# A change to a kernel

A Trainium2 kernel in Tile. Each change is traced through the code before it is run; then its result is given, and at the end why.

## The inputs

From the reference program:

~~~python
D_MODEL = 2048
BATCH = 1
SEQ = 256
DEPTH = 2
GRID_W = 64
CTX_LEN = 256
N_MIXERS = 3
HEAD_DIM = 128
N_HEADS = D_MODEL // HEAD_DIM
N_KV_HEADS = 4
GQA_GROUP = N_HEADS // N_KV_HEADS
Q_BLOCK = 128
ROPE_THETA = 10000.0
D_FF = -(-8 * D_MODEL // (3 * 256)) * 256
HYENA_EMB = 33
HYENA_ORDER = 64
HYENA_FAST_DECAY = 0.3
HYENA_SLOW_DECAY = 1.5
HYENA_TARGET = 1e-2
N_MOD = 6
NORM_EPS = 1e-6
F32 = jnp.float32
kernel_name = 'hybrid_hyena_shortconv_gqa_dit_trunk'
_drawn_inputs = setup_inputs
def setup_inputs(seed: int = 0) -> dict:
    key = jax.random.key(seed)
    n_a = len(range(0, DEPTH, N_MIXERS))
    n_b = len(range(1, DEPTH, N_MIXERS))
    n_c = len(range(2, DEPTH, N_MIXERS))
    keys = iter(jax.random.split(key, 40))
    def nrm(shape, scale):
        return jax.random.normal(next(keys), shape, F32) * scale
    d, f = D_MODEL, D_FF
    qkv_cols = (N_HEADS + 2 * N_KV_HEADS) * HEAD_DIM
    return {
        'x': nrm((BATCH, SEQ, d), 1.0),
        'c': nrm((BATCH, d), 1.0),
        'ctx': nrm((BATCH, CTX_LEN, d), 1.0),
        'c_ctx': nrm((d,), 1.0),
        'norm1_g': 1.0 + nrm((DEPTH, d), 0.02),
        'norm2_g': 1.0 + nrm((DEPTH, d), 0.02),
        'w_mod': nrm((DEPTH, d, N_MOD * d), 0.5 * d ** -0.5),
        'b_mod': nrm((DEPTH, N_MOD * d), 0.02),
        'ffn_w_gate': nrm((DEPTH, d, f), d ** -0.5),
        'ffn_w_up': nrm((DEPTH, d, f), d ** -0.5),
        'ffn_w_down': nrm((DEPTH, f, d), f ** -0.5),
        'hy_w_in': nrm((n_a, d, 3 * d), d ** -0.5),
        'hy_b_in': nrm((n_a, 3 * d), 0.02),
        'hy_short_w': nrm((n_a, 3, 3 * d), 3 ** -0.5),
        'hy_short_b': nrm((n_a, 3 * d), 0.02),
        'hy_f_w1': nrm((n_a, HYENA_EMB, HYENA_ORDER), HYENA_EMB ** -0.5),
        'hy_f_b1': nrm((n_a, HYENA_ORDER), 0.1),
        'hy_f_w2': nrm((n_a, HYENA_ORDER, HYENA_ORDER), HYENA_ORDER ** -0.5),
        'hy_f_b2': nrm((n_a, HYENA_ORDER), 0.1),
        'hy_f_w3': nrm((n_a, HYENA_ORDER, HYENA_ORDER), HYENA_ORDER ** -0.5),
        'hy_f_b3': nrm((n_a, HYENA_ORDER), 0.1),
        'hy_f_w4': nrm((n_a, HYENA_ORDER, 2 * d), 0.01),
        'hy_f_freq': 1.0 + nrm((n_a, HYENA_ORDER), 0.02),
        'hy_skip': nrm((n_a, d), 1.0),
        'hy_w_out': nrm((n_a, d, d), d ** -0.5),
        'hy_b_out': nrm((n_a, d), 0.02),
        'sc_w_in': nrm((n_b, d, 3 * d), d ** -0.5),
        'sc_conv_w': nrm((n_b, 3, d), 3 ** -0.5),
        'sc_w_out': nrm((n_b, d, d), d ** -0.5),
        'at_w_qkv': nrm((n_c, d, qkv_cols), d ** -0.5),
        'at_q_g': 1.0 + nrm((n_c, HEAD_DIM), 0.02),
        'at_k_g': 1.0 + nrm((n_c, HEAD_DIM), 0.02),
        'at_w_o': nrm((n_c, d, d), d ** -0.5),
        'final_g': 1.0 + nrm((d,), 0.02),
    }
def setup_inputs(seed=0):
    import zlib
    import numpy as np
    out = dict(_drawn_inputs(seed))
    spreads = {}
    factors = {'norm1_g': 2.882,
     'norm2_g': 6.739,
     'hy_b_in': 3.446,
     'hy_short_b': 3.93,
     'hy_f_b1': 3.921,
     'hy_f_b2': 3.534,
     'hy_f_b3': 2.883,
     'hy_f_freq': 8.0,
     'hy_b_out': 45.847,
     'final_g': 8.09}
    for name, (base, spread) in spreads.items():
        noise = np.random.default_rng([zlib.crc32(name.encode()), seed]).standard_normal(out[name].shape)
        drawn = base * np.exp(spread * noise) if base else spread * noise
        out[name] = jnp.asarray(drawn.astype(out[name].dtype))
    for name, factor in factors.items():
        out[name] = (out[name] * factor).astype(out[name].dtype)
    return out
~~~

## The kernel

This version passes the check below. Parts that the changes do not touch are left out, as marked.

~~~python
import math
from contextlib import ExitStack, nullcontext
import numpy as np
import concourse.bass as bass
import concourse.tile as tile
from concourse import mybir
from concourse.masks import make_identity
from concourse._compat import with_exitstack
F32 = mybir.dt.float32
F32R = mybir.dt.float32r
I32 = mybir.dt.int32
AF = mybir.ActivationFunctionType
ALU = mybir.AluOpType
P = 128
D = 2048
KT = D // P
T = 256
FF = 5632
NFA, NFB = 24, 20
G = 4
EPS = 1e-6
# ... lines 22 to 38 stand in the diff
PI2_1 = 6.28125
PI2_2 = 0.0019350051879882812
PI2_3 = 2.0 * math.pi - PI2_1 - PI2_2
_VEC = [
    ("n1g", 2 * KT), ("n2g", 2 * KT), ("bmod", 2 * 6 * KT), ("hbin", 3 * KT),
    ("hsw", 9 * KT), ("hsb", 3 * KT), ("hbo", KT), ("scw", 3 * KT), ("fg", KT),
]
NV = sum(n for _, n in _VEC)
VOFF = {}
_o = 0
for _n, _c in _VEC:
# ... lines 50 to 64 stand in the diff
    def urgent(n):
        return tc.high_priority(n) if n else nullcontext()
    def nm(s):
        uid[0] += 1
        return f"{s}_{uid[0]}"
    def S(shape, dt=F32, name="s"):
        return slot.tile(shape, dt, tag="slot", name=nm(name))
    def t1(name="t1", dt=F32):
        return tmp.tile([P, T], dt, tag="t1", name=nm(name))
    def t2(name="t2", dt=F32):
        return tmp.tile([P, 512], dt, tag="t2", name=nm(name), bufs=4)
# ... lines 76 to 99 stand in the diff
    ones = cst.tile([P, P], F32, name="ones")
    nc.vector.memset(ones, 1.0)
    ident = cst.tile([P, P], F32, name="ident")
# ... lines 103 to 110 stand in the diff
    NU = 4
    upad = []
    for i in range(NU):
        u = cst.tile([P, T + 2], F32, name=f"upad{i}")
        nc.gpsimd.memset(u, 0.0)
        upad.append(u)
    ucount = [0]
# ... lines 118 to 120 left out
    macc, mval, msc = {}, {}, {}
    for l in range(2):
        for m in range(6):
            macc[l, m] = cst.tile([P, KT, 2], F32, name=f"macc{l}_{m}")
            mval[l, m] = cst.tile([P, KT], F32, name=f"mval{l}_{m}")
# ... lines 126 to 135 left out
    for kb in range(4):
        for m in (1, 0):
            for kt in range(4 * kb, 4 * kb + 4):
                for h in range(2):
                    fin = (kt == 4 * kb + 3 and h == 1)
                    mod_list.append((0, m, kt, h, (4 * kb, 4 * kb + 4) if fin else None))
    for l, ms in ((0, (2,)), (0, (4, 3)), (0, (5,)), (1, (1, 0)), (1, (2,)), (1, (4, 3)), (1, (5,))):
        for kb in range(4):
# ... lines 144 to 148 left out
    def emit_mods(n):
        for _ in range(n):
            if mod_pos[0] >= len(mod_list):
                return
            l, m, kt, h, fin = mod_list[mod_pos[0]]
            mod_pos[0] += 1
            r = rawp.tile([P, 1024], F32, tag="raw", name=nm("mraw"))
            nc.sync.dma_start(out=r, in_=A["wm"][l, m, kt, h])
            nc.vector.scalar_tensor_tensor(
                out=r, in0=r, scalar=1.0, in1=cb[:, h * 1024:(h + 1) * 1024],
                op0=ALU.mult, op1=ALU.mult, accum_out=macc[l, m][:, kt, h:h + 1])
            if fin:
                mod_finish(l, m, *fin)
    def mods_through(n):
        emit_mods(max(0, n - mod_pos[0]))
    mod_end = {(e[0], e[1], e[2] // 4): i + 1 for i, e in enumerate(mod_list)}
    def need_mods(l, m, kb=3):
        mods_through(mod_end[l, m, kb])
    def split(dst_hi, dst_lo, src):
# ... lines 168 to 186 stand in the diff
        emit_mods(n)
    bg = []
    def flush_bg():
        while bg:
            bg.pop(0)()
    def next_chunk():
        i = spos[0]
        spos[0] += 1
        while semit[0] < min(i + LA + 1, len(stream)):
            emit_chunk(semit[0])
            semit[0] += 1
# ... lines 198 to 221 stand in the diff
        for _ in range(3):
# ... lines 223 to 229 stand in the diff
            for i, c in enumerate(cols):
                nc.tensor.matmul(p[:, h:h + 1], c, ones[:, 0:1], start=(i == 0), stop=(i == len(cols) - 1))
# ... lines 232 to 244 stand in the diff
        def fin(raw=False):
            q = ps("pr")
            nc.tensor.matmul(q[:, 0:T], ones, d, start=True, stop=True)
            if raw:
                return q[:, 0:T]
            r = cst.tile([P, T], F32, tag="rstd", name=nm("rstd"), bufs=1)
            nc.scalar.copy(out=r, in_=q[:, 0:T])
            return r
        return fin
    class Acc:
        def __init__(self):
            self.t = None
        def add(self, x4):
            sq = S([P, 4, T], F32, "sq")
            nc.scalar.activation(out=sq, in_=x4, func=AF.Square)
            h = t2("sqh").rearrange("p (a b) -> p a b", a=2)
            nc.vector.tensor_tensor(out=h, in0=sq[:, 0:2, :], in1=sq[:, 2:4, :], op=ALU.add)
            if self.t is None:
                self.t = S([P, 2, T], F32, "ssacc")
# ... lines 264 to 282 stand in the diff
            kt = 4 * kb + j
# ... lines 284 to 312 stand in the diff
    def load_filter(b):
        w4 = S([P, 512], F32, "w4")
        nc.sync.dma_start(out=w4, in_=A["w4"][b])
        sk = tmp.tile([1, 512], F32, tag="t2", name=nm("skip"), bufs=4)
        nc.sync.dma_start(out=sk, in_=A["hy_skip"][0:1, b * 512:(b + 1) * 512])
        w4t.append(w4)
        skt.append(sk)
    def sin_task(i):
        if i == 0:
            st0["h"] = sin_layer(fw1, zT, 0, L_ORD)
        elif i == 1:
            st0["h"] = sin_layer(fw2, st0["h"], 1, L_ORD)
# ... lines 325 to 331 stand in the diff
    x0 = []
    def load_x(kb):
# ... lines 334 to 352 stand in the diff
        nc.sync.dma_start(out=kdt["kd"], in_=A["k_kd"])
        kdt["dec"] = S([P, 2, 512], F32, "dec")
# ... lines 355 to 367 stand in the diff
        kt = S([P, 2, 512], F32, "Kspec")
        for j in range(2):
# ... lines 370 to 376 stand in the diff
        Kb[b].append(kt)
    def load_m():
        r = rawp.tile([P, 1024], F32, tag="raw", name=nm("draw"))
        nc.sync.dma_start(out=r, in_=A["k_m"])
        split(m_hi, m_lo, r)
    def a_task(kb):
        make_a(acts0, kb, x0[kb], st0["r"], 0, True)
    def seq(*steps):
        for s in steps:
            if isinstance(s, int):
# ... lines 387 to 398 stand in the diff
        a_task(kb)
    segs = []
# ... lines 401 to 407 stand in the diff
    def stage1(g):
        def run():
            pss = four_ps()
            lin(pss, a0, 0, KB1, True, True)
            pt = S([P, 4, T], F32, "part")
            for n in range(G):
                nc.scalar.activation(out=pt[:, n, :], in_=pss[n][:, 0:T], func=AF.Identity, bias=V("hbin", g * 4 + n))
            part[g] = pt
        return run
# ... lines 417 to 422 stand in the diff
        need_mods(0, 0, kb)
        a_task(kb)
    segs.insert(len(segs) - len(s1_groups) // 2 + 1, Seg(lambda: bg.append(lambda: late_act(2))))
    segs.append(Seg(lambda: late_act(3)))
    segs.append(Seg(load_m))
    def conv(u, out_ap, w, b_ap):
        c = t1("cv")
        if b_ap is None:
            nc.scalar.activation(out=c, in_=u[:, 1:T + 1], func=AF.Copy, scale=w(1))
# ... lines 432 to 438 left out
    x1c, x0c, vx, vT, Y, Z0 = {}, {}, {}, {}, {}, {}
    def stage2_part(g, dst, hooks={}):
        def run():
            pss = four_ps()
            lin(pss, a0, KB1, KT, True, True, hooks)
            pt = part.pop(g)
            o = S([P, 4, T], F32, "x1c")
            for n in range(G):
                u = next_upad()
                nc.vector.tensor_tensor(out=u[:, 1:T + 1], in0=pss[n][:, 0:T], in1=pt[:, n, :], op=ALU.add)
                hconv(u, o[:, n, :], g * 4 + n)
                if dst is vx:
                    nc.vector.tensor_tensor(out=o[:, n, :], in0=o[:, n, :], in1=x1c[g - 8][:, n, :], op=ALU.mult)
            dst[g % 4] = o
        return run
# ... lines 454 to 464 stand in the diff
    def seg_T(b):
        def run():
            h, l = S([P, 2, 512], F32R, "vTh"), S([P, 2, 512], F32R, "vTl")
            for t in range(2):
                pt = ps("pT")
                for n in range(G):
                    nc.tensor.transpose(out=pt[:, n * P:(n + 1) * P], in_=vx[b][:, n, t * P:(t + 1) * P], identity=ident)
                split(h[:, t, :], l[:, t, :], pt)
            vT[b] = (h, l)
        return run
    def seg_D(b):
        def run():
            h, l = vT.pop(b)
            U = []
            for f in range(4):
                pu = ps("pU")
                which, j = f // 2, f % 2
                for t in range(2):
                    c0 = which * 512 + t * 256 + j * P
                    wh, wl = m_hi[:, c0:c0 + P], m_lo[:, c0:c0 + P]
# ... lines 485 to 491 left out
            for j in range(2):
                for which in range(2):
                    a, c = t2("ym"), t2("yn")
                    k1, k2 = (Kc, Ks) if which == 0 else (Ks, Kc)
# ... lines 496 to 501 left out
    def seg_I(b):
        def run():
            yh, yl = Y.pop(b)
            z = S([P, 4, T], F32, "z")
            for n in range(G):
                pz = ps("pz")
                o = pz[:, 0:T]
                i = 0
                for which in range(2):
                    for j in range(2):
                        c0 = which * 512 + j * 256
                        mh, ml = m_hi[:, c0:c0 + 256], m_lo[:, c0:c0 + 256]
                        wh = yh[which][:, j, n * P:(n + 1) * P]
                        wl = yl[which][:, j, n * P:(n + 1) * P]
                        nc.tensor.matmul(o, wh, mh, start=(i == 0), stop=False)
                        nc.tensor.matmul(o, wh, ml, start=False, stop=False)
# ... lines 518 to 538 stand in the diff
            xt = S([P, 4, T], F32, "xres")
            nc.sync.dma_start(out=xt, in_=A["xT"][:, 4 * kb:4 * kb + 4, :])
            xres.append(xt)
    def bias_xres(ng):
        need_mods(0, 2, ng)
        gb = cst.tile([P, 4], F32, tag="gb", name=nm("gb"), bufs=2)
        nc.vector.tensor_tensor(out=gb, in0=mval[0, 2][:, 4 * ng:4 * ng + 4], in1=V("hbo", 4 * ng, 4), op=ALU.mult)
        for j in range(4):
            xa = xres[ng][:, j, :]
# ... lines 548 to 557 stand in the diff
            self.l, self.key = l, key
            self.sc, self.sh = (1, 0) if first else (4, 3)
            self.first = first
            self.h, self.lo = {}, {}
            self.done = 0
            self.pts = []
            entries[key] = self
        def prep(self, i):
            l, k0, n = self.l, 3 * i, min(3, KD - 3 * i)
            need_mods(l, self.sh, (k0 + n - 1) // 4)
            f = S([P, 3, XW], F32, "xs")[:, 0:n, :]
            for j in range(n):
                kt = k0 + j
                nc.scalar.activation(out=f[:, j, 0:T], in_=xres[kt // 4][:, kt % 4, :], func=AF.Copy,
                                     scale=msc[l, self.sc][:, kt:kt + 1])
            nc.vector.tensor_copy(out=f[:, :, T:XW],
                                  in_=mval[l, self.sh][:, k0:k0 + n].unsqueeze(2).to_broadcast([P, n, XW - T]))
            self.h[i], self.lo[i] = S([P, 3, XW], F32R, "xsh")[:, 0:n, :], S([P, 3, XW], F32R, "xsl")[:, 0:n, :]
            split(self.h[i], self.lo[i], f)
        def after(self, ng):
            while 3 * self.done < KD and PREP <= ng:
# ... lines 579 to 598 stand in the diff
            if i == 0:
                hooks = {HS: self.stats}
            else:
                hooks = {HR: self.stats2}
                for j, kb in enumerate(order[:3 - HR]):
                    hooks[HR + 1 + j] = lambda kb=kb: self.act(kb)
            lin(pss, self.rhs, 0, KD, True, True, hooks, XW)
# ... lines 606 to 608 left out
            pt = S([P, 4, T], F32, "pt")
# ... lines 610 to 618 left out
    def plain_part(rhs, k1):
        pss = four_ps()
        lin(pss, rhs, 0, k1, True, True)
        pt = S([P, 4, T], F32, "pt")
        for n in range(G):
            nc.scalar.copy(out=pt[:, n, :], in_=pss[n][:, 0:T])
        return pt, None
    def combine(o, acc, pc, n):
        pt, col = pc
        if col is None:
            nc.vector.tensor_tensor(out=o, in0=acc, in1=pt[:, n, :], op=ALU.add)
        else:
# ... lines 631 to 645 stand in the diff
            entries[key].after(ng)
        if key == "fin" and ng < 3:
            bg.append(lambda: final_scale(ng))
    def wout_seg(name, ng, ks, rhs, l, gate, key, nk, box, mods):
        k0, k1 = ks
# ... lines 651 to 664 stand in the diff
    segs.append(w0(0, (0, 12)))
    segs.append(Seg(seg_I(3)))
    segs.append(w0(0, (12, 16)))
    for ng in range(1, 4):
        segs.append(w0(ng, (0, 16)))
    def ffn(l, key_in, key_out, mods, mods0, nsplit):
        H, part2 = {}, {}
        en = Entry(l, False, key_in)
        def gu_part(g):
            def run():
                part2[g] = en.group(g, (0, 1) if nsplit > 2 else (2, 3, 0, 1)) if g < 2 else plain_part(en.get, KD)
            return Seg(run, [A["wgu"][l, g, c] for c in range(KD // 2)], mods0 if g > 1 else 0.0)
        def gu(g, k0):
            def run():
                if nsplit > 2 and g == 0:
# ... lines 680 to 700 stand in the diff
        f0 = 0
        for ph, nf in enumerate((NFA, NFB)):
# ... lines 703 to 717 stand in the diff
    ffn(0, "n2_0", "n1_1", MF0, MA, NSPLIT)
    e1 = Entry(1, True, "n1_1")
    gcS, cvS, Z1, psc = {}, {}, {}, {}
    def sc_part(i):
        def run():
            psc[i] = e1.group(i, (2, 3, 0, 1))
        return Seg(run, [A["sw_in"][(4, 8)[i], c] for c in range(KD // 2)], 0.0)
    segs.append(sc_part(0))
    segs.append(sc_part(1))
    def sc_seg(kind, b):
# ... lines 728 to 767 stand in the diff
    ffn(1, "n2_1", "fin", 0.2, 0.0, 2)
    def final_scale(kb):
        for j in range(4):
            xa = xres[kb][:, j, :]
# ... lines 772 to 778 stand in the diff
                nc.vector.tensor_tensor(out=o, in0=xres[kb][:, 2 * c:2 * c + 2, :],
                                        in1=r.unsqueeze(1).to_broadcast([P, 2, T]), op=ALU.mult)
# ... lines 781 to 788 stand in the diff
def _chunks(w):
    k, n = w.shape
    return np.ascontiguousarray(
        w.reshape(k // 256, 2, P, n // 512, 512).transpose(3, 0, 2, 1, 4)).reshape(n // 512, k // 256, P, 1024)
def _cols(v):
    return np.ascontiguousarray(v.reshape(-1, P).T)
def _shape_constants():
# ... lines 796 to 799 left out
    fb = np.linspace(1e-4, bands - 1, bands).astype(f32)[None, :]
# ... lines 801 to 807 left out
    dcol = np.exp(-t.astype(np.float64) * step * 512.0 * np.arange(4)[None, :]).astype(f32)
# ... lines 809 to 812 left out
    kd = np.concatenate([pack(np.cos(np.outer(lag, th))), pack(np.sin(np.outer(lag, th)))], axis=1)
# ... lines 814 to 821 left out
def kernel(**inputs):
# ... lines 823 to 825 left out
    arr = {
# ... lines 827 to 841 left out
        "wgu": np.stack([
            _chunks(np.stack([I["ffn_w_gate"][l].reshape(D, FF // 256, 256),
                              I["ffn_w_up"][l].reshape(D, FF // 256, 256)], axis=2).reshape(D, 2 * FF))
            for l in range(2)]),
        "wd": np.stack([_chunks(I["ffn_w_down"][l]) for l in range(2)]),
        "w4": np.ascontiguousarray(I["hy_f_w4"][0].reshape(L_ORD, 2, 4, 512).transpose(2, 1, 0, 3)).reshape(4, P, 512),
    }
    for k in ("hy_f_w1", "hy_f_w2", "hy_skip"):
        arr[k] = np.ascontiguousarray(I[k])
    arr.update(_shape_constants())
    nc = bacc.Bacc("TRN2", target_bir_lowering=False, num_devices=1)
# ... lines 853 to 859 stand in the diff
    return np.ascontiguousarray(got.transpose(2, 1, 0).reshape(1, T, D))
~~~

## The check

Each version is built for the chip and then run in the instruction-level simulator with its race detector on. The run must end, and the outputs must be finite and agree with the reference within bounds. A version can fail by a data race, a semaphore race, a deadlock, NaN or inf, wrong values, a read of memory that it has not written, or a refusal by the build. The simulator fills memory that was never written with NaN and refuses most reads of bytes that still belong to an earlier tile. Tile gives a tile its slot at its first write; tiles of one tag take their slots in the order in which the code first writes them, while other ready work may be reordered; a deadlock over slots is found when the kernel is built.

## Change 1, to the kernel above

~~~diff
--- before.py
+++ after.py
@@ -22,17 +22,17 @@
 L_EMB = 33
 L_ORD = 64
 KB1 = 8
+NLO = 4
 KD = 8
 NSPLIT = 10
 HM = 0.6
 HMO = 0.8
 PREP = 2
-MF0, MA, ML1 = 0.57, 0.9, 0.66
+NX0 = 0
+MF0, MA, ML1 = 0.62, 0.9, 0.6
 HP = 0
 HS, HR = 2, 1
 HT, HD, HI = 1, 1, 4
-NAT = 0
-NATZ = 0
 XW = T + 2
 RSQRT_MAGIC = float(0x5F3759DF)
 ROUND_MAGIC = 12582912.0
@@ -50,15 +50,15 @@
     VOFF[_n] = _o
     _o += _c
 class Seg:
-    def __init__(self, fn, chunks=(), mods=0.0, native=0):
-        self.fn, self.chunks, self.mods, self.native = fn, list(chunks), mods, native
+    def __init__(self, fn, chunks=(), mods=0.0):
+        self.fn, self.chunks, self.mods = fn, list(chunks), mods
 @with_exitstack
 def trunk_kernel(ctx: ExitStack, tc: tile.TileContext, A, out):
     nc = tc.nc
     cst = ctx.enter_context(tc.tile_pool(name="cst", bufs=1))
     rawp = ctx.enter_context(tc.tile_pool(name="rawp", bufs=7))
-    hilo = ctx.enter_context(tc.tile_pool(name="hilo", bufs=3))
-    slot = ctx.enter_context(tc.tile_pool(name="slot", bufs=29))
+    hilo = ctx.enter_context(tc.tile_pool(name="hilo", bufs=4))
+    slot = ctx.enter_context(tc.tile_pool(name="slot", bufs=28))
     tmp = ctx.enter_context(tc.tile_pool(name="tmp", bufs=6))
     psp = ctx.enter_context(tc.tile_pool(name="psp", bufs=8, space=bass.MemoryType.PSUM))
     uid = [0]
@@ -76,24 +76,28 @@
     def ps(name="ps"):
         return psp.tile([P, 512], F32, tag="ps", name=nm(name))
     crow = []
-    for i in range(2):
-        r = S([1, 1024], F32, "crow")
-        nc.sync.dma_start(out=r, in_=A["c"][:, i * 1024:(i + 1) * 1024])
-        crow.append(r)
-    zT = cst.tile([L_EMB, T], F32, name="zT")
+    def load_c():
+        for i in range(2):
+            r = S([1, 1024], F32, "crow")
+            nc.sync.dma_start(out=r, in_=A["c"][:, i * 1024:(i + 1) * 1024])
+            crow.append(r)
+    fpar, fhid = S([P, 1024], F32, "fpar"), S([P, 1024], F32, "fhid")
+    zT = fpar[0:L_EMB, 0:T]
+    fw1 = fpar[0:L_EMB, 256:256 + L_ORD]
+    fw2 = fpar[0:L_ORD, 384:384 + L_ORD]
+    fw3 = fpar[0:L_ORD, 512:512 + P]
+    fcol = cst.tile([P, 4], F32, name="fcol")
     nc.sync.dma_start(out=zT, in_=A["k_zT"])
-    fw1 = cst.tile([L_EMB, L_ORD], F32, name="fw1")
     nc.sync.dma_start(out=fw1, in_=A["hy_f_w1"][0])
-    fcol = cst.tile([P, 4], F32, name="fcol")
     nc.sync.dma_start(out=fcol, in_=A["f_cols"])
-    fw2 = cst.tile([L_ORD, L_ORD], F32, name="fw2")
+    load_c()
     nc.sync.dma_start(out=fw2, in_=A["hy_f_w2"][0])
-    fw3 = cst.tile([L_ORD, P], F32, name="fw3")
     nc.sync.dma_start(out=fw3, in_=A["f_w3x2"])
     vec = cst.tile([P, NV], F32, name="vec")
-    nc.sync.dma_start(out=vec, in_=A["vecs"])
     dcol = cst.tile([P, 2, 4], F32, name="dcol")
-    nc.sync.dma_start(out=dcol, in_=A["k_dcol"])
+    def load_cols():
+        nc.sync.dma_start(out=dcol, in_=A["k_dcol"])
+        nc.sync.dma_start(out=vec, in_=A["vecs"])
     def V(name, i=0, n=1):
         o = VOFF[name] + i
         return vec[:, o:o + n]
@@ -103,8 +107,10 @@
     make_identity(nc, ident)
     epsc = cst.tile([P, 1], F32, name="epsc")
     nc.vector.memset(epsc, EPS)
+    fb = cst.tile([P, 3], F32, name="fb")
+    nc.vector.tensor_scalar(out=fb, in0=fcol[:, 0:3], scalar1=fcol[:, 3:4], scalar2=None, op0=ALU.mult)
     cb = cst.tile([P, D], F32, name="cb")
-    for i in range(4):
+    def c_task(i):
         pc = ps("pc")
         nc.tensor.matmul(pc, ones[0:1, :], crow[i // 2][:, (i % 2) * 512:(i % 2 + 1) * 512], start=True, stop=True)
         nc.scalar.activation(out=cb[:, i * 512:(i + 1) * 512], in_=pc, func=AF.Silu)
@@ -168,19 +174,16 @@
         nc.scalar.copy(out=dst_hi, in_=src)
         nc.vector.tensor_tensor(out=dst_lo, in0=src, in1=dst_hi.bitcast(F32), op=ALU.subtract)
     stream, spos, semit, ready = [], [0], [0], {}
-    LA = 2
+    LA = 3
     credit = [0.0]
     def emit_chunk(i):
-        ap, mods, native = stream[i]
+        ap, mods = stream[i]
         r = rawp.tile([P, 1024], F32, tag="raw", name=nm("wraw"))
         nc.sync.dma_start(out=r, in_=ap)
-        if native:
-            ready[i] = (r, None)
-        else:
-            hi = hilo.tile([P, 1024], F32R, tag="hi", name=nm("whi"))
-            lo = hilo.tile([P, 1024], F32R, tag="lo", name=nm("wlo"))
-            split(hi, lo, r)
-            ready[i] = (hi, lo)
+        hi = hilo.tile([P, 1024], F32R, tag="hi", name=nm("whi"))
+        lo = hilo.tile([P, 1024], F32R, tag="lo", name=nm("wlo"), bufs=NLO)
+        split(hi, lo, r)
+        ready[i] = (hi, lo)
         credit[0] += mods
         n = int(credit[0])
         credit[0] -= n
@@ -198,24 +201,24 @@
         if bg:
             bg.pop(0)()
         return ready.pop(i)
-    def lin(pss, rhs, k0, k1, start, stop, hooks={}, w=T):
+    def lin(pss, rhs, k0, k1, start, stop, hooks={}, w=T, wide=False):
         for kc in range(k0, k1, 2):
             hi, lo = next_chunk()
             if (kc - k0) // 2 in hooks:
                 hooks[(kc - k0) // 2]()
             for kk in range(2):
-                xh, xl = rhs(kc + kk)
+                xh, xl, both = rhs(kc + kk)
                 for n in range(G):
                     o = pss[n][:, 0:w]
                     c0 = kk * 512 + n * P
                     st = start and kc == k0 and kk == 0
                     sp = stop and kc + 2 >= k1 and kk == 1
-                    if lo is None:
-                        nc.tensor.matmul(o, hi[:, c0:c0 + P], xh, start=st, stop=sp)
-                        continue
                     wh, wl = hi[:, c0:c0 + P], lo[:, c0:c0 + P]
-                    nc.tensor.matmul(o, wh, xh, start=st, stop=False)
-                    nc.tensor.matmul(o, wh, xl, start=False, stop=False)
+                    if wide:
+                        nc.tensor.matmul(pss[n], wh, both, start=st, stop=False)
+                    else:
+                        nc.tensor.matmul(o, wh, xh, start=st, stop=False)
+                        nc.tensor.matmul(o, wh, xl, start=False, stop=False)
                     nc.tensor.matmul(o, wl, xh, start=False, stop=sp)
     def rsqrt_steps(v, y, a, b):
         nc.vector.tensor_scalar(out=y.bitcast(I32), in0=v.bitcast(I32), scalar1=-0.5, scalar2=RSQRT_MAGIC, op0=ALU.mult, op1=ALU.add)
@@ -223,7 +226,15 @@
             nc.vector.tensor_tensor(out=a, in0=y, in1=y, op=ALU.mult)
             nc.vector.scalar_tensor_tensor(out=b, in0=a, scalar=-0.5, in1=v, op0=ALU.mult, op1=ALU.mult)
             nc.vector.scalar_tensor_tensor(out=y, in0=b, scalar=1.5, in1=y, op0=ALU.add, op1=ALU.mult)
-    def rstd_from(parts):
+    def rsqrt_pool(v, y, a, b):
+        g = nc.gpsimd
+        g.tensor_scalar(out=y.bitcast(I32), in0=v.bitcast(I32), scalar1=-0.5, scalar2=RSQRT_MAGIC, op0=ALU.mult, op1=ALU.add)
+        for _ in range(3):
+            g.tensor_tensor(out=a, in0=y, in1=y, op=ALU.mult)
+            g.tensor_tensor(out=b, in0=a, in1=v, op=ALU.mult)
+            g.tensor_scalar(out=a, in0=b, scalar1=-0.5, scalar2=1.5, op0=ALU.mult, op1=ALU.add)
+            g.tensor_tensor(out=y, in0=y, in1=a, op=ALU.mult)
+    def rstd_from(parts, tail):
         p = ps("pss")
         for h in range(2):
             cols = [t[:, j, h * P:(h + 1) * P] for t in parts for j in range(t.shape[1])]
@@ -232,13 +243,7 @@
         rs = cst.tile([P, 4, 2], F32, tag="rs", name=nm("rs"), bufs=2)
         v, y, a, b = rs[:, 0, :], rs[:, 1, :], rs[:, 2, :], rs[:, 3, :]
         nc.scalar.activation(out=v, in_=p[:, 0:2], func=AF.Identity, scale=1.0 / D, bias=epsc)
-        g = nc.gpsimd
-        g.tensor_scalar(out=y.bitcast(I32), in0=v.bitcast(I32), scalar1=-0.5, scalar2=RSQRT_MAGIC, op0=ALU.mult, op1=ALU.add)
-        for _ in range(3):
-            g.tensor_tensor(out=a, in0=y, in1=y, op=ALU.mult)
-            g.tensor_tensor(out=b, in0=a, in1=v, op=ALU.mult)
-            g.tensor_scalar(out=a, in0=b, scalar1=-0.5, scalar2=1.5, op0=ALU.mult, op1=ALU.add)
-            g.tensor_tensor(out=y, in0=y, in1=a, op=ALU.mult)
+        (rsqrt_steps if tail else rsqrt_pool)(v, y, a, b)
         d = t1("rdiag")
         for h in range(2):
             nc.scalar.activation(out=d[:, h * P:(h + 1) * P], in_=ident, func=AF.Copy, scale=y[:, h:h + 1])
@@ -264,19 +269,20 @@
                 nc.vector.tensor_copy(out=self.t, in_=h)
             else:
                 nc.vector.tensor_tensor(out=self.t, in0=self.t, in1=h, op=ALU.add)
-        def rstd(self):
-            return rstd_from([self.t])
-    def act_tiles(nat=0):
-        n = (KT - nat + 3) // 4
-        hs = [S([P, 4, T], F32R, "ah") for _ in range(n)]
-        ls = [S([P, 4, T], F32R, "al") for _ in range(n)]
-        full = {}
-        if nat:
-            t = S([P, 4, T], F32, "af")
-            full = {KT - nat + i: t[:, i, :] for i in range(nat)}
-        return hs, ls, full
-    def getter(hs, ls, full):
-        return lambda k: (full[k], None) if k in full else (hs[k // 4][:, k % 4, :], ls[k // 4][:, k % 4, :])
+        def rstd(self, tail=False):
+            return rstd_from([self.t], tail)
+    def pairs(n, name):
+        ts = [S([P, 2, 2, T], F32R, name) for _ in range(n // 2)]
+        def get(k):
+            t = ts[k // 2]
+            return t[:, k % 2, 0, :], t[:, k % 2, 1, :], t[:, k % 2, :, :].rearrange("p a b -> p (a b)")
+        get.ts = ts
+        return get
+    def fold(p, o):
+        b = t1("fb")
+        nc.scalar.copy(out=b, in_=p[:, T:2 * T])
+        nc.vector.tensor_tensor(out=o, in0=p[:, 0:T], in1=b, op=ALU.add)
+        return o
     def make_a(acts, kb, xt, rstd, l, first):
         sc, sh = (1, 0) if first else (4, 3)
         for j in range(4):
@@ -284,29 +290,26 @@
             u = t1("an")
             nc.vector.scalar_tensor_tensor(out=u, in0=xt[:, j, :], scalar=msc[l, sc][:, kt:kt + 1], in1=rstd,
                                            op0=ALU.mult, op1=ALU.mult)
-            if kt in acts[2]:
-                nc.scalar.activation(out=acts[2][kt], in_=u, func=AF.Identity, bias=mval[l, sh][:, kt:kt + 1])
-                continue
-            hi = acts[0][kb][:, j, :]
+            hi, lo, _ = acts(kt)
             nc.scalar.activation(out=hi, in_=u, func=AF.Identity, bias=mval[l, sh][:, kt:kt + 1])
-            nc.vector.scalar_tensor_tensor(out=acts[1][kb][:, j, :], in0=u, scalar=mval[l, sh][:, kt:kt + 1],
+            nc.vector.scalar_tensor_tensor(out=lo, in0=u, scalar=mval[l, sh][:, kt:kt + 1],
                                            in1=hi.bitcast(F32), op0=ALU.add, op1=ALU.subtract)
     def sin_layer(w, rhs, bcol, n):
         p = ps("pf")
         nc.tensor.matmul(p[:n, :T], w, rhs, start=True, stop=True)
         y = tmp.tile([n, T], F32, tag="t1", name=nm("fy"))
-        nc.vector.tensor_scalar(out=y, in0=p[:n, :T], scalar1=fcol[:n, bcol:bcol + 1], scalar2=fcol[:n, 3:4],
-                                op0=ALU.add, op1=ALU.mult)
+        g = nc.vector
+        g.tensor_scalar(out=y, in0=p[:n, :T], scalar1=fcol[:n, 3:4], scalar2=fb[:n, bcol:bcol + 1], op0=ALU.mult, op1=ALU.add)
         k = tmp.tile([n, T], F32, tag="t1", name=nm("fk"))
-        nc.vector.tensor_scalar(out=k, in0=y, scalar1=1.0 / (2 * math.pi), scalar2=ROUND_MAGIC, op0=ALU.mult, op1=ALU.add)
-        nc.vector.tensor_scalar(out=k, in0=k, scalar1=-ROUND_MAGIC, scalar2=None, op0=ALU.add)
+        g.tensor_scalar(out=k, in0=y, scalar1=1.0 / (2 * math.pi), scalar2=ROUND_MAGIC, op0=ALU.mult, op1=ALU.add)
+        g.tensor_scalar(out=k, in0=k, scalar1=-ROUND_MAGIC, scalar2=None, op0=ALU.add)
         for c in (PI2_1, PI2_2, PI2_3):
-            nc.vector.scalar_tensor_tensor(out=y, in0=k, scalar=-c, in1=y, op0=ALU.mult, op1=ALU.add)
-        nc.vector.tensor_scalar(out=y, in0=y, scalar1=3.1415925, scalar2=-3.1415925, op0=ALU.min, op1=ALU.max)
-        h = cst.tile([n, T], F32, tag=f"fh{n}", name=nm("fh"), bufs=1)
+            g.scalar_tensor_tensor(out=y, in0=k, scalar=-c, in1=y, op0=ALU.mult, op1=ALU.add)
+        g.tensor_scalar(out=y, in0=y, scalar1=3.1415925, scalar2=-3.1415925, op0=ALU.min, op1=ALU.max)
+        h = fhid[0:n, bcol * T:(bcol + 1) * T]
         nc.scalar.activation(out=h, in_=y, func=AF.Sin)
         return h
-    acts0 = act_tiles(NAT)
+    acts0 = pairs(KT, "ax")
     m_hi, m_lo = S([P, 1024], F32R, "mh"), S([P, 1024], F32R, "ml")
     Kb, w4t, skt = [], [], []
     st0 = {}
@@ -325,7 +328,7 @@
         else:
             h = sin_layer(fw3, st0["h"], 2, P)
             nc.gpsimd.memset(h[L_ORD:P, 0:1], 0.0)
-            hn = cst.tile([P, T], F32, name="hneg")
+            hn = fhid[:, 3 * T:4 * T]
             nc.scalar.copy(out=hn[0:L_ORD, :], in_=h[0:L_ORD, :])
             nc.scalar.activation(out=hn[L_ORD:P, :], in_=h[L_ORD:P, :], func=AF.Copy, scale=-1.0)
             st0["hs"] = (h, hn)
@@ -334,19 +337,19 @@
         xt = S([P, 4, T], F32, "xin")
         nc.sync.dma_start(out=xt, in_=A["xT"][:, 4 * kb:4 * kb + 4, :])
         x0.append(xt)
+    sq0 = []
     def sq_task(kb):
-        if kb == 0:
-            st0["pss"] = ps("pss0")
         sq = S([P, 4, T], F32, "sq0")
         nc.scalar.activation(out=sq, in_=x0[kb], func=AF.Square)
-        for j in range(4):
-            nc.tensor.matmul(st0["pss"][:, 0:T], ones, sq[:, j, :], start=(kb == 0 and j == 0), stop=(kb == 3 and j == 3))
+        sq0.append(sq)
+        if kb:
+            nc.gpsimd.tensor_tensor(out=sq0[0], in0=sq0[0], in1=sq, op=ALU.add)
     def rstd_task():
-        v = S([P, T], F32, "rv")
-        y = cst.tile([P, T], F32, tag="rstd", name=nm("rstd"), bufs=1)
-        nc.vector.tensor_scalar(out=v, in0=st0["pss"][:, 0:T], scalar1=1.0 / D, scalar2=EPS, op0=ALU.mult, op1=ALU.add)
-        rsqrt_steps(v, y, S([P, T], F32, "ra"), S([P, T], F32, "rb"))
-        st0["r"] = y
+        h = t2("sqh").rearrange("p (a b) -> p a b", a=2)
+        nc.vector.tensor_tensor(out=h, in0=sq0[0][:, 0:2, :], in1=sq0[0][:, 2:4, :], op=ALU.add)
+        st0["fin"] = rstd_from([h], False)
+    def rfin_task():
+        st0["r"] = st0["fin"]()
     kdt = {}
     def load_k():
         kdt["kd"] = S([P, 1024], F32, "kd")
@@ -355,13 +358,13 @@
         nc.sync.dma_start(out=kdt["dec"], in_=A["k_decay"])
     def kfil_task(b, t):
         if t == 0:
-            st0["k"] = [S([P, 2, 512], F32, "kfil") for _ in range(2)]
+            st0["k", b] = [S([P, 2, 512], F32, "kfil") for _ in range(2)]
         for which in range(2):
             p = ps("pkf")
             nc.tensor.matmul(p, st0["hs"][which][:, t * P:(t + 1) * P], w4t[b], start=True, stop=True)
-            c = st0["k"][which][:, t, :]
-            nc.vector.scalar_tensor_tensor(out=c, in0=p, scalar=dcol[:, t, b:b + 1], in1=kdt["dec"][:, t, :],
-                                           op0=ALU.mult, op1=ALU.mult)
+            c = st0["k", b][which][:, t, :]
+            nc.scalar.activation(out=c, in_=p, func=AF.Copy, scale=dcol[:, t, b:b + 1])
+            (nc.gpsimd if which else nc.vector).tensor_tensor(out=c, in0=c, in1=kdt["dec"][:, t, :], op=ALU.mult)
             if which == 0 and t == 0:
                 nc.gpsimd.tensor_tensor(out=c[0:1, :], in0=c[0:1, :], in1=skt[b], op=ALU.add)
     def kspec_task(b, which):
@@ -370,7 +373,7 @@
             pk = ps("pk")
             for t in range(2):
                 c0 = which * 512 + t * 256 + j * P
-                nc.tensor.matmul(pk, kdt["kd"][:, c0:c0 + P], st0["k"][which][:, t, :], start=(t == 0), stop=(t == 1))
+                nc.tensor.matmul(pk, kdt["kd"][:, c0:c0 + P], st0["k", b][which][:, t, :], start=(t == 0), stop=(t == 1))
             nc.scalar.activation(out=kt[:, j, :], in_=pk, func=AF.Copy, scale=1.0 / T)
         if which == 0:
             Kb.append([])
@@ -387,12 +390,14 @@
                 emit_mods(s)
             else:
                 s[0](*s[1:])
-    seq((load_x, 0), 2, (sin_task, 0), (load_x, 1), 1, (sin_task, 1), (load_x, 2), (load_filter, 0), 1,
-        (sin_task, 2), (load_k,), (load_x, 3), 1, (sq_task, 0), 1, (kfil_task, 0, 0), (sq_task, 1), 1, (kfil_task, 0, 1),
-        (sq_task, 2), (load_filter, 1), 1, (kspec_task, 0, 0), 1, (kspec_task, 0, 1), (sq_task, 3), 1,
-        (kfil_task, 1, 0), 2, (kfil_task, 1, 1), (load_filter, 2), 1, (rstd_task,), (kspec_task, 1, 0), 2, (kspec_task, 1, 1), 2,
-        (kfil_task, 2, 0), 2, (kfil_task, 2, 1), (load_filter, 3), 1, (kspec_task, 2, 0), 2, (kspec_task, 2, 1), 2,
-        (kfil_task, 3, 0), (a_task, 0), 1, (kfil_task, 3, 1), 2, (kspec_task, 3, 0), 2, (kspec_task, 3, 1))
+    seq((load_x, 0), (load_x, 1), (load_x, 2), (load_x, 3), (load_filter, 0), (load_k,), 1, (load_cols,),
+        (sin_task, 0), (sq_task, 0), (sin_task, 1), (sq_task, 1), (sin_task, 2), (sq_task, 2), (sq_task, 3),
+        (c_task, 0), (c_task, 1), (c_task, 2), (c_task, 3), (load_filter, 1), 1, (load_filter, 2),
+        (kfil_task, 0, 0), 1, (kfil_task, 0, 1), 1, (kfil_task, 1, 0), 1, (kfil_task, 1, 1), 1,
+        (kspec_task, 0, 0), 1, (kspec_task, 0, 1), 1, (load_filter, 3),
+        (kfil_task, 2, 0), 1, (rstd_task,), 1, (kfil_task, 2, 1), 1, (kspec_task, 1, 0), 2, (rfin_task,), (kspec_task, 1, 1), 2,
+        (kfil_task, 3, 0), 1, (a_task, 0), (kfil_task, 3, 1), 2, (kspec_task, 2, 0), 3, (kspec_task, 2, 1), 3,
+        (kspec_task, 3, 0), 2, (kspec_task, 3, 1))
     mods_through(32)
     rstd0 = st0["r"]
     for kb in range(1, KB1 // 4):
@@ -401,7 +406,7 @@
     X = {}
     def four_ps():
         return [ps() for _ in range(G)]
-    a0 = getter(*acts0)
+    a0 = acts0
     part = {}
     def win_chunks(g, c0, c1):
         return [A["hw_in"][g, c] for c in range(c0, c1)]
@@ -417,6 +422,7 @@
     s1_groups = []
     for b in range(4):
         s1_groups += [4 + b, 8 + b]
+    s1_groups += range(NX0)
     for g in s1_groups:
         segs.append(Seg(stage1(g), win_chunks(g, 0, KB1 // 2), mods=8.0 / len(s1_groups)))
     def late_act(kb):
@@ -454,11 +460,15 @@
     def stage2_x0(g, hooks={}):
         def run():
             pss = four_ps()
-            lin(pss, a0, 0, KT, True, True, hooks)
+            lin(pss, a0, KB1 if g < NX0 else 0, KT, True, True, hooks)
+            pt = part.pop(g, None)
             o = S([P, 4, T], F32, "x0c")
             for n in range(G):
                 u = next_upad()
-                nc.scalar.activation(out=u[:, 1:T + 1], in_=pss[n][:, 0:T], func=AF.Identity, bias=V("hbin", g * 4 + n))
+                if pt is not None:
+                    nc.vector.tensor_tensor(out=u[:, 1:T + 1], in0=pss[n][:, 0:T], in1=pt[:, n, :], op=ALU.add)
+                else:
+                    nc.scalar.activation(out=u[:, 1:T + 1], in_=pss[n][:, 0:T], func=AF.Identity, bias=V("hbin", g * 4 + n))
                 hconv(u, o[:, n, :], g * 4 + n)
             x0c[g] = o
         return run
@@ -518,21 +528,20 @@
                         nc.tensor.matmul(o, wl, mh, start=False, stop=(i == 3))
                         i += 1
                 nc.vector.tensor_tensor(out=z[:, n, :], in0=o, in1=x0c[b][:, n, :], op=ALU.mult)
-            zh, zl = S([P, 4, T], F32R, "zh"), S([P, 4, T], F32R, "zl")
-            m = G - (NATZ if b == 3 else 0)
-            if m:
-                split(zh[:, 0:m, :], zl[:, 0:m, :], z[:, 0:m, :])
-            Z0[b] = (zh, zl, z)
+            zp = pairs(4, "zx")
+            for i in range(2):
+                split(zp.ts[i][:, :, 0, :], zp.ts[i][:, :, 1, :], z[:, 2 * i:2 * i + 2, :])
+            Z0[b] = zp
         return run
     for b in range(4):
         hx1 = {HT: seg_T(b - 1)} if b else {}
         hv = {HD: seg_D(b - 1)} if b else {}
-        hx0 = {HI: seg_I(b - 1)} if b else {}
+        hx0 = {(min(HI, 3) if b < NX0 else HI): seg_I(b - 1)} if b else {}
         if b == 3:
             hx0[1], hx0[6] = seg_T(3), seg_D(3)
         segs.append(Seg(stage2_part(4 + b, x1c, hx1), win_chunks(4 + b, KB1 // 2, KT // 2), mods=HM))
         segs.append(Seg(stage2_part(8 + b, vx, hv), win_chunks(8 + b, KB1 // 2, KT // 2), mods=HM))
-        segs.append(Seg(stage2_x0(b, hx0), win_chunks(b, 0, KT // 2), mods=HM))
+        segs.append(Seg(stage2_x0(b, hx0), win_chunks(b, KB1 // 2 if b < NX0 else 0, KT // 2), mods=HM))
     xres = []
     def load_xres():
         for kb in range(4):
@@ -548,10 +557,7 @@
             nc.scalar.activation(out=xa, in_=xa, func=AF.Identity, bias=gb[:, j:j + 1])
     segs.append(Seg(load_xres))
     def z0(k):
-        zh, zl, z = Z0[k // 4]
-        if k >= KT - NATZ:
-            return z[:, k % 4, :], None
-        return zh[:, k % 4, :], zl[:, k % 4, :]
+        return Z0[k // 4](k % 4)
     acc_box, entries = {}, {}
     class Entry:
         def __init__(self, l, first, key):
@@ -579,20 +585,20 @@
                 bg.append(lambda i=self.done: self.prep(i))
                 self.done += 1
         def rhs(self, k):
-            return self.h[k // 3][:, k % 3, :], self.lo[k // 3][:, k % 3, :]
+            return self.h[k // 3][:, k % 3, :], self.lo[k // 3][:, k % 3, :], None
         def stats(self):
             with urgent(HP):
                 self.fin = acc_box[self.key].rstd()
         def stats2(self):
             with urgent(HP):
                 self.r = self.fin()
-            self.acts = act_tiles()
+            self.acts = pairs(KT, "ax")
         def act(self, kb, hp=0):
             need_mods(self.l, self.sh, kb)
             with urgent(hp):
                 make_a(self.acts, kb, xres[kb], self.r, self.l, self.first)
         def get(self, k):
-            return getter(*self.acts)(k)
+            return self.acts(k)
         def group(self, i, order):
             flush_bg()
             pss = four_ps()
@@ -631,15 +637,16 @@
             nc.vector.scalar_tensor_tensor(out=o, in0=acc, scalar=col[:, n:n + 1], in1=pt[:, n, :],
                                            op0=ALU.add, op1=ALU.add)
         return o
-    def resid(pss, ng, l, gate, key):
+    def resid(pss, ng, l, gate, key, wide):
         with urgent(HP if ng == 3 and key is not None else 0):
-            resid_now(pss, ng, l, gate, key)
-    def resid_now(pss, ng, l, gate, key):
+            resid_now(pss, ng, l, gate, key, wide)
+    def resid_now(pss, ng, l, gate, key, wide):
         for n in range(G):
             kt = ng * 4 + n
             xa = xres[kt // 4][:, kt % 4, :]
-            nc.vector.scalar_tensor_tensor(out=xa, in0=pss[n][:, 0:T], scalar=mval[l, gate][:, kt:kt + 1], in1=xa,
-                                           op0=ALU.mult, op1=ALU.add)
+            for c in range(2 if wide else 1):
+                nc.vector.scalar_tensor_tensor(out=xa, in0=pss[n][:, c * T:(c + 1) * T], scalar=mval[l, gate][:, kt:kt + 1],
+                                               in1=xa, op0=ALU.mult, op1=ALU.add)
         if key is not None:
             acc_box.setdefault(key, Acc()).add(xres[ng])
         if key in entries:
@@ -651,14 +658,13 @@
         def run():
             if k0 == 0:
                 box[ng] = four_ps()
-            lin(box[ng], rhs, k0, k1, k0 == 0, k1 == nk)
+            lin(box[ng], rhs, k0, k1, k0 == 0, k1 == nk, wide=(l == 1))
             if k1 == nk:
                 need_mods(l, gate, ng)
                 if key == "n2_0":
                     bias_xres(ng)
-                resid(box.pop(ng), ng, l, gate, key)
-        return Seg(run, [A[name][ng, c] for c in range(k0 // 2, k1 // 2)], mods,
-                   NATZ // 2 if name == "hw_out" and k1 == nk else 0)
+                resid(box.pop(ng), ng, l, gate, key, l == 1)
+        return Seg(run, [A[name][ng, c] for c in range(k0 // 2, k1 // 2)], mods)
     box0 = {}
     def w0(ng, ks):
         return wout_seg("hw_out", ng, ks, z0, 0, 2, "n2_0", KT, box0, HMO)
@@ -680,21 +686,21 @@
                     en.act(2)
                     en.act(3)
                 pss = four_ps()
-                lin(pss, en.get, k0, KT, True, True)
-                if g % 2 == 0:
-                    H[g // 2] = (S([P, 4, T], F32R, "hh"), S([P, 4, T], F32R, "hl"))
-                hh, hl = H[g // 2]
-                c = (g % 2) * 2
+                wide = k0 == 0
+                lin(pss, en.get, k0, KT, True, True, wide=wide)
+                H[g] = pairs(2, "hx")
                 ht = t2("ht")
-                v = [p[:, 0:T] for p in pss]
                 if k0:
                     pc = part2.pop(g)
-                    v = [combine(t1("cg"), v[n], pc, n) for n in range(G)]
+                    v = [combine(t1("cg"), pss[n][:, 0:T], pc, n) for n in range(G)]
+                else:
+                    v = [fold(pss[n], t1("cg")) for n in range(G)]
                 for j in range(2):
                     sg = t1("sg")
                     nc.scalar.activation(out=sg, in_=v[j], func=AF.Silu)
                     nc.vector.tensor_tensor(out=ht[:, j * T:(j + 1) * T], in0=v[2 + j], in1=sg, op=ALU.mult)
-                split(hh[:, c:c + 2, :], hl[:, c:c + 2, :], ht.rearrange("p (a b) -> p a b", a=2))
+                hx = H[g].ts[0]
+                split(hx[:, :, 0, :], hx[:, :, 1, :], ht.rearrange("p (a b) -> p a b", a=2))
             return Seg(run, [A["wgu"][l, g, c] for c in range(k0 // 2, KT // 2)], mods)
         for g in range(nsplit):
             segs.append(gu_part(g))
@@ -703,15 +709,13 @@
             for g in range(f0 // 2, (f0 + nf) // 2):
                 segs.append(gu(g, KD if g < nsplit else 0))
             def h(k, f0=f0):
-                k += f0
-                hh, hl = H[k // 4]
-                return hh[:, k % 4, :], hl[:, k % 4, :]
+                return H[(k + f0) // 2](k % 2)
             for ng in range(4):
                 def run(ng=ng, h=h, nf=nf, ph=ph):
                     pss = four_ps()
-                    lin(pss, h, 0, nf, True, True)
+                    lin(pss, h, 0, nf, True, True, wide=True)
                     need_mods(l, 5, ng)
-                    resid(pss, ng, l, 5, key_out if ph == 1 else None)
+                    resid(pss, ng, l, 5, key_out if ph == 1 else None, True)
                 segs.append(Seg(run, [A["wd"][l, ng, c] for c in range(f0 // 2, (f0 + nf) // 2)],
                                 mods if ng < 3 or ph == 0 else 0.0))
             f0 += nf
@@ -728,40 +732,43 @@
         k0 = KD if kind != "gb" and b == 0 else 0
         def run():
             pss = four_ps()
-            lin(pss, e1.get, k0, KT, True, True)
+            wide = k0 == 0
+            lin(pss, e1.get, k0, KT, True, True, wide=wide)
             if kind == "gc":
                 o = S([P, 4, T], F32, "gc")
                 for n in range(G):
                     if k0:
                         combine(o[:, n, :], pss[n][:, 0:T], psc[0], n)
                     else:
-                        nc.scalar.copy(out=o[:, n, :], in_=pss[n][:, 0:T])
+                        fold(pss[n], o[:, n, :])
                 gcS[b] = o
             elif kind == "xv":
                 o = S([P, 4, T], F32, "cvS")
                 for n in range(G):
                     u = next_upad()
-                    v = pss[n][:, 0:T]
+                    v = t1("cx")
                     if k0:
-                        v = combine(t1("cx"), v, psc[1], n)
+                        combine(v, pss[n][:, 0:T], psc[1], n)
+                    else:
+                        fold(pss[n], v)
                     nc.vector.tensor_tensor(out=u[:, 1:T + 1], in0=v, in1=gcS[b][:, n, :], op=ALU.mult)
                     conv(u, o[:, n, :], lambda j, n=n: V("scw", j * KT + b * 4 + n), None)
                 cvS[b] = o
             else:
-                zh, zl = S([P, 4, T], F32R, "zh"), S([P, 4, T], F32R, "zl")
+                zp = pairs(4, "zx")
                 z = cvS[b]
                 for n in range(G):
-                    nc.vector.tensor_tensor(out=z[:, n, :], in0=pss[n][:, 0:T], in1=z[:, n, :], op=ALU.mult)
-                split(zh, zl, z)
-                Z1[b] = (zh, zl)
+                    nc.vector.tensor_tensor(out=z[:, n, :], in0=fold(pss[n], t1("cz")), in1=z[:, n, :], op=ALU.mult)
+                for i in range(2):
+                    split(zp.ts[i][:, :, 0, :], zp.ts[i][:, :, 1, :], z[:, 2 * i:2 * i + 2, :])
+                Z1[b] = zp
         g = {"gb": 0, "gc": 4, "xv": 8}[kind] + b
         return Seg(run, [A["sw_in"][g, c] for c in range(k0 // 2, KT // 2)], ML1)
     for b in range(4):
         for kind in ("gc", "xv", "gb"):
             segs.append(sc_seg(kind, b))
     def z1(k):
-        zh, zl = Z1[k // 4]
-        return zh[:, k % 4, :], zl[:, k % 4, :]
+        return Z1[k // 4](k % 4)
     box1 = {}
     for ng in range(4):
         segs.append(wout_seg("sw_out", ng, (0, 16), z1, 1, 2, "n2_1", KT, box1, ML1 if ng < 3 else 0.0))
@@ -772,7 +779,7 @@
             nc.scalar.activation(out=xa, in_=xa, func=AF.Copy, scale=V("fg", kb * 4 + j))
     def final():
         final_scale(3)
-        r = acc_box["fin"].rstd()(raw=True)
+        r = acc_box["fin"].rstd(tail=True)(raw=True)
         for kb in range(4):
             for c in range(2):
                 o = S([P, 2, T], F32, "fo")
@@ -781,8 +788,8 @@
                 nc.sync.dma_start(out=out[:, 4 * kb + 2 * c:4 * kb + 2 * c + 2, :], in_=o)
     segs.append(Seg(final))
     for s in segs:
-        for i, ap in enumerate(s.chunks):
-            stream.append((ap, s.mods, i >= len(s.chunks) - s.native))
+        for ap in s.chunks:
+            stream.append((ap, s.mods))
     for s in segs:
         s.fn()
     assert spos[0] == len(stream) and mod_pos[0] == len(mod_list), (spos, len(stream), mod_pos, len(mod_list))
@@ -853,7 +860,7 @@
     A = {k: nc.dram_tensor(f"in_{k}", v.shape, mybir.dt.from_np(v.dtype), kind="ExternalInput").ap()
          for k, v in arr.items()}
     out = nc.dram_tensor("out_0", (P, KT, T), F32, kind="ExternalOutput").ap()
-    with tile.TileContext(nc) as tc:
+    with tile.TileContext(nc, schedule_with_timeline_sim=True) as tc:
         trunk_kernel(tc, A, out)
     r = run_bass_kernel_spmd(nc, [{f"in_{k}": v for k, v in arr.items()}], core_ids=[0])
     got = r.results[0]["out_0"]
~~~

### Trace

1. The hunks, in order:
 - Constants: `NLO`, `NX0 = 0`, new mod rates; the native path is removed from `Seg`.
 - Pools: `hilo` 3 to 4, `slot` 29 to 28.
 - Start: `load_c`; `zT`, `fw1`, `fw2`, `fw3` become slices of slot tile `fpar`; `fhid` is new; `load_cols` defers `vec` and `dcol`.
 - `fb` is added; the loop that fills `cb` becomes `c_task(i)`.
 - `LA = 3`; `emit_chunk` always splits.
 - `lin` takes triples and a `wide` form over 512 PSUM columns.
 - `rsqrt_pool`, `rstd_from(parts, tail)`, `pairs`, `fold`, `make_a` on pairs.
 - `sin_layer` writes `fhid`; `sq_task`, `rstd_task`, `rfin_task`; `kfil_task` on ScalarE, then VectorE or GpSimd.
 - A new `seq(...)` order.
 - Stage 2, Z0, Entry, `resid`, `ffn`, `sc_seg`, z1 on pairs; `fold` in `ffn` and `sc_seg`; `final` with `tail=True`.
 - The `TileContext` argument.

2. Space per partition. `hi` and `lo` are 4096 bytes each, so one more buffer of each adds 8192. One slot fewer takes off 4096. Leaving `cst`: `zT` 1024, `fw1` 256, `fw2` 256, `fw3` 512, `fh64` 1024, `fh128` 1024, `hneg` 1024, in all 5120. `fb` adds 12 bytes before padding. The net is 8192 - 4096 - 5120 + 12 = -1012, so the footprint shrinks.

3. `fpar` and `fhid`: do the slices collide? `zT` takes columns 0:256, `fw1` 256:320, `fw2` 384:448, `fw3` 512:640. Each is loaded by its own DMA before `sin_task` 0, 1 and 2. `h` goes to `fhid[0:n, bcol * T:(bcol + 1) * T]` for bcol 0, 1, 2, and `hn` to 768:1024. All are disjoint. Every matmul reads exactly the loaded rows: 33 for `fw1` and `zT`, 64 for the other two.

4. `fb` multiplies `fcol[:, 0:3]` by `fcol[:, 3:4]`. The DMA `nc.sync.dma_start(out=fcol, in_=A["f_cols"])` stands earlier. Then `p*freq + b*freq` equals the former `(p + b)*freq`. Closed.

5. `cb`: who writes it, and before which read? Previously the four trips of `for i in range(4)` filled it while the constants were being set up. After the change the only writer is `nc.scalar.activation(out=cb[:, i * 512:(i + 1) * 512], in_=pc, func=AF.Silu)` inside `def c_task(i):`. The name `c_task` is new, so lines the change does not touch cannot call it. Its calls are the four entries of `seq(...)`.
 The reader is `emit_mods`: `op0=ALU.mult, op1=ALU.mult, accum_out=...` with `in1=cb[:, h * 1024:(h + 1) * 1024]`. In `seq`, an integer step runs `emit_mods(s)` on the spot.

6. The `seq` list by hand.
 - Steps 1 to 4: `load_x` 0 to 3.
 - Step 5: `(load_filter, 0)`. Step 6: `(load_k,)`.
 - Step 7: the integer `1`, so `emit_mods(1)`.
 - Step 8: `(load_cols,)`. Then `sin_task` 0 to 2 interleaved with the four `sq_task` calls.
 - Only then `(c_task, 0), (c_task, 1), (c_task, 2), (c_task, 3)`.
 At step 7, does `mod_pos[0]` point at a real entry? It is 0, and `mod_list[0]` is `(0, 1, 0, 0, None)` from kb=0, m=1, kt=0, h=0. No early return is taken. The call loads `r` and then multiplies it by `cb[:, 0:1024]`.

7. Could dependency tracking repair this? The tracker follows program order, so a read traced before a write gives a write-after-read edge: `c_task(0)` and `c_task(1)` must follow this read. No schedule may move the writes ahead of it. `cb` also has no slot yet, since a tile gets its slot at its first write. Could another line fill `cb`? Its allocation `cb = cst.tile([P, D], F32, name="cb")` has no memset in the printed lines, and the passing kernel had no need of one in the omitted ones. The read therefore takes 1024 elements per partition that nothing has written. If it ran, NaN would go into `macc[0, 1][:, 0, 0:1]`, and from there into the scale of the first norm.

8. The next integer step stands after `c_task` 3 and `(load_filter, 1)`, so later reads of `cb` are covered. Only the first is not. `vec` is read at the earliest through `V`, after `load_cols`; `mod_finish` needs `fin`, and the first entry has `None`.

9. Weight rotation: with `LA = 3`, `next_chunk` at i emits up to i+3, so chunks i to i+3 are live: four of four. For i=0 these are 0 to 3; for i=5, chunk 8 takes chunk 4's buffers, whose matmuls were traced during the previous trip. The last trips are capped by `len(stream)`. No slot cycle.

10. `wide`: `nc.tensor.matmul(pss[n], wh, both, start=st, stop=False)` covers 512 fp32 columns, one bank. With `st` on kk=0 of the first chunk it clears and overwrites all 512. The following `wl` product on `pss[n][:, 0:T]` has `start=False` and accumulates, as the Trainium skill's PSUM page states for a set bit. The second half receives only `wh*xl`. `fold` copies 256:512 to SBUF and adds it to 0:256, so only one PSUM operand enters the VectorE add. `resid` adds both halves with the gate. The sums agree.

11. Callers of `lin`: `a0`, `z0`, `z1`, `h` and `en.get` return triples through `pairs`. `Entry.rhs` returns `None` third and is used with `wide` false. FFN uses `H[(k + f0) // 2](k % 2)`: for f0=24, k=0 this is H[12], element 0, as written by g=12. Closed.

12. `rstd_task`: `h` has shape [P, 2, 256], so `cols` has two entries per half, and the four squares are summed through `sq0[0]`. GpSimd touches only SBUF here and in `kfil_task`, where ScalarE evacuates the bank first. Slots early on: `fpar`, `fhid`, two `crow`, four `xin`, three `w4`, `kd`, `dec` and four `sq0` make 17 of 28 before the filters, and several are released after that. No deadlock shows in the printed part.

13. Weighing: step 6 is certain on every schedule, because program order itself places the read of `cb` before its only writer. It is met first, in the opening instructions. The forecast is a failure through a read of memory never written, found when that tile has no written bytes to give; NaN on the way would be its consequence.

Verdict before the run: it reads memory that it has not written, or goes out of bounds (chance of passing: 4 in 100).

### Result

The version read memory that it had not written, or went out of bounds.

~~~text
RuntimeError: Attempt to read data for sbuf tensor cb_98 (id: 17) accessed memory that's uninitialized
~~~

## Trying a fix

Steps 6 and 7 of the trace found it. The tile `cb_98` is `cb`, and the read is the one traced by the integer `1` ahead of `(load_cols,)`. The repair moves that `1` behind the four `c_task` entries, so `emit_mods` still runs as often before `(a_task, 0)`.

~~~diff
--- before.py
+++ after.py
@@ -391,7 +391,7 @@
             else:
                 s[0](*s[1:])
-    seq((load_x, 0), (load_x, 1), (load_x, 2), (load_x, 3), (load_filter, 0), (load_k,), 1, (load_cols,),
+    seq((load_x, 0), (load_x, 1), (load_x, 2), (load_x, 3), (load_filter, 0), (load_k,), (load_cols,),
         (sin_task, 0), (sq_task, 0), (sin_task, 1), (sq_task, 1), (sin_task, 2), (sq_task, 2), (sq_task, 3),
-        (c_task, 0), (c_task, 1), (c_task, 2), (c_task, 3), (load_filter, 1), 1, (load_filter, 2),
+        (c_task, 0), (c_task, 1), (c_task, 2), (c_task, 3), 1, (load_filter, 1), 1, (load_filter, 2),
         (kfil_task, 0, 0), 1, (kfil_task, 0, 1), 1, (kfil_task, 1, 0), 1, (kfil_task, 1, 1), 1,
         (kspec_task, 0, 0), 1, (kspec_task, 0, 1), 1, (load_filter, 3),
~~~

Every read of `cb` now follows all four of its writers in program order. The integers before `(a_task, 0)` still sum to 16, the entries that finish block 0 of both modulations. Space is unchanged. The open risk is a hidden second fault: 28 slots are tight around `seg_D`, where eight activation tiles, eight spectra, parts and four spectrum products meet, partly in lines left out. That weighs moderately; a pass is likelier. Chance of passing: 83 in 100.

The patched version passed the check.

The run confirms that the read of `cb` was the fault and that no second one showed in the simulator; the patched version was not run on a chip. The patch cures the order and keeps the rest of the change. It gives up one thing: the first modulation product is no longer traced ahead of the sine and square tasks. The worry over 28 slots, partly a guess at left-out lines, did not come true.

## Why change 1 failed

A read must be traced after the writes that supply its data: dependency tracking keeps the traced order of a read and a later write, so it cannot supply what is missing. The rule comes from the code and the message. Before the change, the loop `for i in range(4)` filled `cb` ahead of every `emit_mods`.

The result on a chip would be unreliable too (not run): the code multiplies by whatever those bytes hold and accumulates the result into `macc[0, 1]`.

The trace in hindsight. The forecast was right, and for the true cause. Steps 5 and 6 decided it, and step 7 rightly rules out a cure by scheduling. Recounted: step 2's net of -1012 bytes, 17 slots in step 12, and H[12] in step 11 all hold.

Step 7's remark that the omitted lines had no memset of `cb` was a guess, which the message bears out. The later findings on `wide`, `fold` and the slots are borne out for the simulator by the patched version, which keeps those lines.

To carry over. When a setup loop is turned into tasks of an ordered list, check that each step which reads its result, bare integers that run `emit_mods` included, stands after the last task that writes what it reads.
